# A change to a kernel

A Trainium2 kernel in raw Bass. Each change is traced through the code before it is run; then its result is given, and at the end why.

## The inputs

From the reference program:

~~~python
D_MODEL = 1024
BATCH = 1
SEQ = 512
DEPTH = 2
DEC_BATCH = 8
DEC_SEQ = 4
PAST_LEN = 1024
PAGE_SIZE = 128
W_CONV = D_MODEL // 4
W_POOL = D_MODEL // 4
W_ATTN = D_MODEL - W_CONV - W_POOL
N_HEADS = 8
HEAD_DIM = W_ATTN // N_HEADS
CONV_WIDTH = 3
POOL_WINDOWS = (2, 4, 8, 16)
POOL_GROUP = W_POOL // len(POOL_WINDOWS)
POOL_PREV = max(POOL_WINDOWS) - 1
IDX_HEADS = 8
IDX_DIM = 64
TOPK_MAX = 256
NUM_BUCKETS = 32
MAX_DISTANCE = 128
D_FF = ((8 * D_MODEL // 3 + 127) // 128) * 128
Q_BLOCK = 128
EPS = 1e-6
SPLITS = (W_CONV, W_CONV, W_CONV, W_POOL, W_ATTN, W_ATTN, W_ATTN, IDX_HEADS * IDX_DIM, IDX_DIM, IDX_HEADS)
D_IN = sum(SPLITS)
kernel_name = "hymba_conv_pool_dsa_macaron_step"
_drawn_inputs = setup_inputs
def setup_inputs(seed: int = 0) -> dict:
    key = jax.random.key(seed)
    ks = jax.random.split(key, 32)
    n_pages = PAST_LEN // PAGE_SIZE
    n_used = DEC_BATCH * n_pages
    n_phys = n_used + max(1, n_used // 4)
    f32 = jnp.float32
    def nrm(k, shape, scale=1.0):
        return jax.random.normal(k, shape, f32) * scale
    def gain(k, shape):
        return 1.0 + 0.01 * jax.random.normal(k, shape, f32)
    page_table = jax.random.permutation(ks[7], n_phys)[:n_used].reshape(DEC_BATCH, n_pages).astype(jnp.int32)
    return {
        'x_prompt': nrm(ks[0], (BATCH, SEQ, D_MODEL)),
        'x_sample': nrm(ks[1], (DEC_BATCH, DEC_SEQ, D_MODEL)),
        'cache_k': nrm(ks[2], (DEPTH, n_phys, PAGE_SIZE, N_HEADS, HEAD_DIM)),
        'cache_v': nrm(ks[3], (DEPTH, n_phys, PAGE_SIZE, N_HEADS, HEAD_DIM)),
        'cache_kidx': nrm(ks[4], (DEPTH, n_phys, PAGE_SIZE, IDX_DIM)),
        'state_conv': nrm(ks[5], (DEPTH, DEC_BATCH, CONV_WIDTH - 1, W_CONV)),
        'state_pool': nrm(ks[6], (DEPTH, DEC_BATCH, POOL_PREV, W_POOL)),
        'page_table': page_table,
        'norm_ffn1': gain(ks[8], (DEPTH, D_MODEL)),
        'ffn1_gate': nrm(ks[9], (DEPTH, D_MODEL, D_FF), D_MODEL ** -0.5),
        'ffn1_up': nrm(ks[10], (DEPTH, D_MODEL, D_FF), D_MODEL ** -0.5),
        'ffn1_down': nrm(ks[11], (DEPTH, D_FF, D_MODEL), D_FF ** -0.5),
        'norm_mix': gain(ks[12], (DEPTH, D_MODEL)),
        'w_in': nrm(ks[13], (DEPTH, D_MODEL, D_IN), D_MODEL ** -0.5),
        'conv_w': nrm(ks[14], (DEPTH, CONV_WIDTH, W_CONV), 0.5),
        'pool_w': nrm(ks[15], (DEPTH, len(POOL_WINDOWS), POOL_GROUP, POOL_GROUP), POOL_GROUP ** -0.5),
        'pool_scale': gain(ks[16], (DEPTH, W_POOL)),
        'w_o': nrm(ks[17], (DEPTH, D_MODEL, D_MODEL), D_MODEL ** -0.5),
        'norm_ffn2': gain(ks[18], (DEPTH, D_MODEL)),
        'ffn2_gate': nrm(ks[19], (DEPTH, D_MODEL, D_FF), D_MODEL ** -0.5),
        'ffn2_up': nrm(ks[20], (DEPTH, D_MODEL, D_FF), D_MODEL ** -0.5),
        'ffn2_down': nrm(ks[21], (DEPTH, D_FF, D_MODEL), D_FF ** -0.5),
        'rel_bias': nrm(ks[22], (NUM_BUCKETS, N_HEADS), 0.5),
        'norm_final': gain(ks[23], (D_MODEL,)),
    }
def setup_inputs(seed=0):
    import zlib
    import numpy as np
    out = dict(_drawn_inputs(seed))
    spreads = {}
    factors = {'norm_ffn1': 4.194,
     'norm_mix': 2.67,
     'pool_scale': 8.0,
     'norm_ffn2': 8.0,
     'norm_final': 5.796}
    for name, (base, spread) in spreads.items():
        noise = np.random.default_rng([zlib.crc32(name.encode()), seed]).standard_normal(out[name].shape)
        drawn = base * np.exp(spread * noise) if base else spread * noise
        out[name] = __import__('jax').numpy.asarray(drawn.astype(out[name].dtype))
    for name, factor in factors.items():
        out[name] = (out[name] * factor).astype(out[name].dtype)
    return out
~~~

## The kernel

This version passes the check below. Parts that the changes do not touch are left out, as marked.

~~~python
from contextlib import ExitStack
import numpy as np
import concourse.bass as bass
from concourse import mybir
F32 = mybir.dt.float32
F32R = mybir.dt.float32r
I32 = mybir.dt.int32
ACT = mybir.ActivationFunctionType
ALU = mybir.AluOpType
ds = bass.ds
P = 128
D, SEQ, DEPTH, DB, DT, PAST, PAGE = 1024, 512, 2, 8, 4, 1024, 128
DFF, NH, HD, IH, ID = 2816, 8, 64, 8, 64
WC, WP, WA = 256, 256, 512
NPG = PAST // PAGE
TOK = SEQ + DB * DT
HT = TOK // 2
KC = D // P
FB = DFF // 256
EPS = 1e-6
TOPK_P, TOPK_S = 128, 256
LS = PAST + 8
# ... lines 23 to 29 left out
RAW_SLOTS, SPLIT_SLOTS = 3, 6
# ... lines 31 to 50 left out
    pb, ph, pt = p // 32, p % 32 // 4, p % 4
# ... lines 52 to 73 left out
    b = np.where(n < 16, n, np.minimum(large, 31))
    assert (b[dist >= FAR] == 31).all()
    return (np.arange(32)[:, None] == b[None, :]).astype(np.float32)
Z_TILES = ['KI', 'WI', 'QI0', 'QI1', 'QI2', 'QI3',
# ... lines 78 to 86 stand in the diff
STEPS = VFIRST + 16
TICK_AT = {s: t for t, s in enumerate((2, 3, 5, 6, 8, 9, 10, 11, 12, 13, 14, 15, 16, 18, 19, 21, 22, 24))}
QB_OF = lambda n: QB - 1 - n // 4
PTR_AT = {10: 0, 18: 1}
# ... lines 91 to 120 left out
KSLOT = [(2, 0, 1, 3)[u % 4] for u in range(16)]
VSLOT = [0, 1, 0, 1, 4, 2, 3, 0, 5, 1, 2, 3, 5, 0, 2, 1]
# ... lines 123 to 143 left out
def trunk(nc, a):
    ctx = ExitStack()
    with ctx:
        sem_n = [0]
        def sem(name):
            sem_n[0] += 1
            return ctx.enter_context(nc.semaphore(name))
# ... lines 151 to 161 left out
        h_hi = at("h_hi", [P, KC, TOK], r_hhi, F32R)
        h_lo = at("h_lo", [P, KC, TOK], r_hlo, F32R)
# ... lines 164 to 183 left out
        w_hi = at("w_hi", [P, SPLIT_SLOTS, 1024], r_whi, F32R)
        w_lo = at("w_lo", [P, SPLIT_SLOTS, 1024], r_wlo, F32R)
# ... lines 186 to 203 left out
        ki = at("ki", [P, TOK], r_ki)
        wi = at("wi", [P, TOK], r_wi)
# ... lines 206 to 223 left out
        kidxT = [at(f"kidxT{r}", [P, LS], o) for r, o in enumerate((r_vn, r_vn + LS * 4, r_ws, r_pb + 2720))]
        bias_s = at("bias_s", [P, LS], region(LS * 4))
        cst = at("cst", [P, NCONST], region(NCONST * 4))
        rms = at("rms", [P, TOK], r_pb)
# ... lines 228 to 253 left out
        halves = lambda ap: ap.rearrange("p (a b) -> p a b", a=2)
        WOFF = {1: 0, 2: 2 * P, 3: 5 * P}
        ps = ctx.enter_context(nc.psum_tensor("ps", [P, 8, 512], F32))
        pair = lambda p, rows=P, n=HT: ps[0:rows, 2 * p:2 * p + 2, 0:n]
# ... lines 258 to 262 left out
        tiles = sem("tiles")
        x_updates = sem("x_updates")
        sq_done, ssum_done = sem("sq_done"), sem("ssum_done")
        sum_mm, root_done, rms_done = sem("square_sum_mm"), sem("rms_root_done"), sem("rms_done")
        final_mm, final_root, final_rms = sem("final_sum_mm"), sem("final_root_done"), sem("final_rms_done")
        gr_done, up_done = sem("gate_scaled_done"), sem("up_scaled_done")
# ... lines 269 to 274 stand in the diff
        s_in, s_rel, s_oh, s_scr = sem("start_loads"), sem("rel_bias_loaded"), sem("onehots_loaded"), sem("bias_scratch")
        s_xrow = [sem(f"xrow{t}") for t in range(5)]
        zeroed, relx_done, tp_done = sem("zeroed"), sem("relx_done"), sem("tp_done")
        vecs_done, st_loaded, pw_loaded, st_done = sem("vecs_done"), sem("st_loaded"), sem("pw_loaded"), sem("st_done")
        z_done, wt_done, relu_done, iacc_done = sem("z_done"), sem("wt_done"), sem("relu_done"), sem("iacc_done")
        kidx_loaded = sem("kidx_loaded")
        kit_done, score_mm, srelu_done, sc_done = sem("kit_done"), sem("score_mm"), sem("srelu_done"), sem("sc_done")
# ... lines 282 to 301 left out
        def hold(eng, who, s, v):
            eng.wait_ge(s, v)
            eng.sem_inc(passed[who], 1)
        def unit0(l, ph):
            return l * U_LAYER + (0, U_FFN, U_FFN + U_MIX)[ph]
        def tile0(l, ph):
            return l * T_LAYER + T_START + (0, T_FFN, T_FFN + T_MIX)[ph]
        def x0(l, ph):
            return l * X_LAYER + X_START + (0, 8 * FB, 8 * FB + 8, X_LAYER)[ph]
        def T(l, name):
# ... lines 312 to 317 stand in the diff
            return l * (16 * (U_LAYER // 3) + twice) + 32 * i + 16 * (before + c // 3 + 1) + (twice if ph else 0)
        TAIL = SEQ - 15
        NEWROWS = DB * DT
# ... lines 321 to 324 left out
        def _(sp):
            def load(l, ph, i, c, dst, src):
                hold(sp, "sp", units_split, unit0(l, ph) + 6 * i + c + 1)
                sp.dma_start(dst, src).then_inc(loaded[c % 3], 16)
            def k_rows(c):
                return raw[:, c % 3, :].rearrange("p (k n) -> p k n", k=KC)
            def index_pages(l, b, pgs):
                for pg in pgs:
                    page = sp.value_load(pt_sb[0:1, ds(b * NPG + pg, 1)], min_val=0, max_val=last_page)
                    sp.dma_start(kipages[:, pg, ds(b, 1), :].rearrange("p o d -> p (o d)"), a['cache_kidx'][l, page, :, :]).then_inc(kidx_loaded, 16)
# ... lines 335 to 447 left out
            for t in range(5):
                sp.wait_ge(y_done[t], 1)
                dst = (a['y_prompt'][0, t * P:(t + 1) * P, :] if t < 4 else a['y_sample'].rearrange("b t d -> (b t) d"))
                sp.dma_start(dst, yst[0:rows_of(t), t, :]).then_inc(s_y[t % 2], 16)
            sp.wait_ge(s_y[0], 48)
            sp.wait_ge(s_y[1], 32)
            for out in (out_k, out_v):
                sp.wait_ge(out[0], DEPTH * 48)
                sp.wait_ge(out[1], DEPTH * 32)
            sp.wait_ge(out_small, 16 + DEPTH * 16 * OUT_SMALL)
            sp.wait_ge(out_tail, DEPTH * 16 * OUT_TAIL)
        @block.scalar
        def _(act):
            def hi(l, ph, i, c, n=1024, slot_free=None):
                if slot_free is not None:
                    act.wait_ge(tiles, slot_free)
                act.wait_ge(loaded[c % 3], raw_loads(l, ph, i, c))
                act.activation(w_hi[:, c % 6, 0:n], raw[:, c % 3, 0:n], ACT.Copy).then_inc(units_hi, 1)
            def square(k, c):
                if c >= 3:
                    act.wait_ge(ssum_done, k * (KC - 1) + c - 2)
                slot = 1 + c % 2 if c else 0
                act.activation(sq[:, slot, :], xT[:, c, :], ACT.Square).then_inc(sq_done, 1)
            def split_x(l, ph, xready):
                k = norm_no(l, ph)
                for c in range(KC):
                    act.wait_ge(x_updates, xready - (KC - 1 - c))
                    act.activation(h_hi[:, c, :], xT[:, c, :], ACT.Copy, scale=gain(l, ph, c)).then_inc(hhi_done, 1)
# ... lines 476 to 485 stand in the diff
                    act.activation(yT[:, c, :], xT[:, c, :], ACT.Copy, scale=gain(DEPTH, 0, c)).then_inc(hhi_done, 1)
                    square(3 * DEPTH, c)
# ... lines 488 to 496 stand in the diff
            def ffn(l, f):
                ph = 2 * f
                t0, s0 = tile0(l, ph), (l * 2 + f) * 2 * FB
                def silu_of(i, m):
                    act.wait_ge(gr_done, s0 + 2 * i + m + 1)
                    act.activation(silu[:, m, :], silu[:, m, :], ACT.Silu).then_inc(silu_done, 1)
                def act_high(i, buf):
                    for m in range(2):
                        act.wait_ge(gu_done, s0 + 2 * i + m + 1)
                        act.activation(act_hi[:, buf, m, :], gated[:, m, :], ACT.Copy).then_inc(acthi_done, 1)
                root(norm_no(l, ph), 3)
                hi(l, ph, 0, 3)
# ... lines 509 to 537 left out
            act.wait_ge(x_updates, X_START)
            for c in range(KC):
                act.activation(h_hi[:, c, :], xT[:, c, :], ACT.Copy, scale=gain(0, 0, c)).then_inc(hhi_done, 1)
                if c in (1, 2):
                    hi(0, 0, 0, c - 1)
            hi(0, 0, 0, 2)
            act.wait_ge(tiles, 7)
            act.activation(far_sb[:, :], ps[0:NH, 4, 0:1], ACT.Copy, scale=-1.0).then_inc(tp_done, 1)
            act.wait_ge(tp_done, 2)
            act.activation(tp_sb[:, P - 1:NTP], ps[0:NH, 4, 0:NTN], ACT.Identity, bias=far_sb[:, 0:1]).then_inc(tp_done, 1)
            for c in range(KC):
# ... lines 549 to 575 stand in the diff
                for j in range(2):
                    zdst |= {n + str(j): cz[:, q, :] for q, n in enumerate(('CG', 'XIN', 'BG', 'U'))}
                def z(name):
                    act.wait_ge(tiles, T(l, name))
                    act.activation(halves(zdst[name]), pair(Z_PAIR[Z_NO[name]]), ACT.Copy, scale=zscale.get(name, 1.0)).then_inc(z_done, 1)
                def hi_m(c):
                    prev = c - 6
                    name = ('KI' if prev < 2 else Z_TILES[max(prev - 2, 1)] if prev < 28 else f'WO{prev - 28}')
                    hi(l, 1, 0, c, slot_free=T(l, name))
                def hi_o(c):
                    if c < 30:
                        act.wait_ge(sout_mm, l * 16 + 8)
                        hi(l, 1, 0, c)
                    elif c < 34:
                        act.wait_ge(sout_mm, l * 16 + (15, 16)[(c - 30) // 2])
                        hi(l, 1, 0, c)
                    else:
                        hi(l, 1, 0, c, slot_free=T(l, f'WO{c - 34}'))
                def z_with_hi(first, last, ahead=4):
                    for n in range(first, last):
                        if n + ahead < 6:
                            hi(l, 1, 0, n + ahead)
                        else:
                            hi_m(n + ahead)
                        z(Z_TILES[n])
                def prompt_relu(n):
                    L = (2 + n % 3) * P
                    act.wait_ge(tiles, T(l, f'IS{n}'))
                    if n >= 2:
                        act.wait_ge(iacc_done, l * 27 + 2 * (n - 1))
                    act.activation(prelu[:, n % 2, :, 0:L], pair(2 + n % 2, P, L), ACT.Relu, scale=ID ** -0.5).then_inc(relu_done, 1)
# ... lines 607 to 613 stand in the diff
                for n in range(3, 6):
                    prompt_relu(n)
                z_with_hi(5, 6)
# ... lines 617 to 622 left out
                z_with_hi(6, 7)
                act.wait_ge(tiles, T(l, 'SC'))
                for dst in (work_s, keep_s):
                    act.activation(dst[:, :].rearrange("p (a b) -> p a b", a=2), ps[0:64, 0:2, 0:LH // 2], ACT.Copy).then_inc(sc_done, 1)
                def tail(j):
                    act.wait_ge(tiles, T(l, f'TL{j}'))
                    act.activation(tail_st[:, j, :], ps[0:47, 4, 0:P], ACT.Copy).then_inc(tail_done, 1)
                    act.activation(conv_st[:, j, 0:P], ps[0:6 * DB, 4, P:2 * P], ACT.Copy).then_inc(tail_done, 1)
                    act.activation(conv_st[0:2, j, P:2 * P], ps[0:2, 4, 2 * P:3 * P], ACT.Copy).then_inc(tail_done, 1)
                def pooled(j, p):
                    act.wait_ge(tiles, T(l, f'PM{j}'))
                    act.activation(halves(cat[:, 2 + j, :]), pair(p), ACT.Copy, scale=lvec(l, POOL_SC + j)).then_inc(pm_done, 1)
# ... lines 635 to 639 left out
                act.wait_ge(tiles, T(l, 'KIN'))
                act.activation(ki_st[:, 0:4, :], ps[:, 5, 0:4 * ID].rearrange("p (t d) -> p t d", d=ID), ACT.Copy).then_inc(kin_done, 1)
                act.activation(ki_st[0:NEWROWS, 4, :], ps[0:NEWROWS, 5, 4 * ID:5 * ID], ACT.Copy).then_inc(kin_done, 1)
# ... lines 643 to 649 left out
                for t in range(5):
                    act.wait_ge(tiles, T(l, f'NT{t}'))
                    act.activation(vn[0:rows_of(t), t, :], ps[0:rows_of(t), NT_BANK[t] + 1, :], ACT.Copy).then_inc(vn_done, 1)
                def from_ring(name, dst, n=512):
                    act.wait_ge(tiles, T(l, name))
                    act.activation(dst, ps[:, RING_BANKS[RING_NO[name] % NRB], 0:n], ACT.Copy).then_inc(ring_act, 1)
                def attention_out(m):
                    act.wait_ge(tiles, T(l, f'PO{m}'))
# ... lines 658 to 660 left out
                    act.activation(cat[:, 4 + m % 4, P * QB_OF(m):P * QB_OF(m) + P], ps[:, 7, 0:P], ACT.Copy).then_inc(po_done, 1)
                for s in range(STEPS):
# ... lines 663 to 672 left out
                    if t >= 2:
                        if t >= 3:
                            act.wait_ge(tiles, T(l, f'PO{t - 3}'))
# ... lines 676 to 691 left out
                    if s in CAT_AT:
# ... lines 693 to 697 left out
                        act.activation(cat_hi(c), cat[:, c, :], ACT.Copy).then_inc(cathi_done, 1)
# ... lines 699 to 703 left out
                for c in range(4, KC):
                    act.activation(cat_hi(c)[:, 0:SEQ], cat[:, c, 0:SEQ], ACT.Copy).then_inc(cathi_done, 1)
                act.wait_ge(ring_dve, (l + 1) * RING_D)
                act.activation(h_hi[:, 4:8, SEQ:TOK], cat[:, 4:8, SEQ:TOK], ACT.Copy).then_inc(cathi_done, 1)
# ... lines 708 to 711 left out
                act.wait_ge(tiles, T(l, 'WO7'))
                split_x(l, 2, x0(l, 2))
                ffn(l, 1)
                if l + 1 < DEPTH:
                    for c in range(3):
                        hi(l + 1, 0, 0, c, slot_free=tile0(l, 2) + 12 * (FB - 2) + (7, 8, 16)[c])
                    split_x(l + 1, 0, x0(l + 1, 0))
            final_x(x0(DEPTH, 0))
# ... lines 720 to 723 left out
            for t in (0, 2, 4):
                act.wait_ge(tiles, T_START + DEPTH * T_LAYER + 1 + t)
                b0 = 2 * (t % 3)
                act.activation(yst[0:rows_of(t), t, :].rearrange("p (a b) -> p a b", a=2), ps[0:rows_of(t), b0:b0 + 2, :], ACT.Copy,
                               scale=rtok[0:rows_of(t), t:t + 1]).then_inc(y_done[t], 1)
        @block.gpsimd
        def _(pool):
# ... lines 731 to 747 stand in the diff
                        lo(l, ph, j, c)
                for c in range(U_FFN - 2, U_FFN):
                    lo(l, ph, 0, c)
            pool.memset(pw[:, :, :], 0.0).then_inc(zeroed, 1)
            pool.sem_inc(units_split, RAW_SLOTS)
            for l in range(DEPTH):
# ... lines 754 to 761 left out
                def conv_products(j):
# ... lines 763 to 769 left out
                    pool.tensor_tensor(ucx_new[:, :, 2:6], new(cz[:, 0, SEQ:TOK], DT), new(cz[:, 1, SEQ:TOK], DT), ALU.mult).then_inc(ucx_done, 1)
# ... lines 771 to 802 left out
                def pool_diff(j):
                    u, (d, m, w) = cz[:, 3, :], pb
                    link(pool.tensor_scalar(m[:, 15:NPX], w[:, 15:NPX], cst[:, CO['rwin'] + j:CO['rwin'] + j + 1], None, ALU.mult))
                    link(pool.tensor_tensor(m[:, 15:31], w[:, 15:31], cst[:, CO['rcnt'] + 16 * j:CO['rcnt'] + 16 * j + 16], ALU.mult))
# ... lines 807 to 816 stand in the diff
                lo(l, 1, 0, 15)
                conv_sum(0, 1)
                lo(l, 1, 0, 16)
                windows(0, 0)
                lo(l, 1, 0, 17)
                hold(pool, "pool", units_split, unit0(l, 1) + 18 + RAW_SLOTS)
                windows(0, 1)
                lo(l, 1, 0, 18)
                pool_diff(0)
                lo(l, 1, 0, 19)
                for c in range(20, 28):
                    lo(l, 1, 0, c)
# ... lines 829 to 846 left out
                for t in range(DT):
                    pool.dma_start(a['pool_sample'].rearrange("l b t (j c) -> l b t j c", c=P)[l, :, 11 + t, :, :],
                                 tail_st[15 + t:15 + t + 4 * DB - 3:4, :, :]).then_inc(out_tail, 16)
                for t in range(2):
                    pool.dma_start(a['conv_sample'].rearrange("l b t (j c) -> l b t j c", c=P)[l, :, t, :, :],
                                 conv_st[4 + t:4 + t + 6 * DB - 5:6, :, 0:P]).then_inc(out_tail, 16)
                pool.dma_start(a['conv_prompt'].rearrange("l b t (j c) -> l (b t) j c", c=P)[l, :, :, :], conv_st[0:2, :, P:2 * P]).then_inc(out_tail, 16)
                def natural_rows(name, t, rows, out):
                    dst = (a[name + '_prompt'].rearrange("l b s h d -> l (b s) (h d)")[l, t * P:(t + 1) * P, :] if t < 4
                           else a[name + '_sample'].rearrange("l b s h d -> l (b s) (h d)")[l, :, :])
                    pool.dma_start(dst, rows).then_inc(out[t % 2], 16)
# ... lines 858 to 864 left out
                for c in range(28, 36):
                    lo(l, 1, 0, c)
# ... lines 867 to 869 left out
        def _(dve):
# ... lines 871 to 873 left out
                    dve.wait_ge(ssum_done, k * (KC - 1) + c - 1)
                dve.tensor_tensor(sq[:, 0, :], sq[:, 0, :], sq[:, 1 + c % 2, :], ALU.add).then_inc(ssum_done, 1)
            def recip(k):
# ... lines 877 to 885 stand in the diff
                    dve.tensor_tensor(normed[:, c % 4, :], xT[:, c, :], rms[:, :], ALU.mult).then_inc(normed_done, 1)
                    if c % 2:
# ... lines 888 to 895 stand in the diff
                ph = 2 * f
                t0, s0, xb = tile0(l, ph), (l * 2 + f) * 2 * FB, x0(l, ph)
                nxt = (l, 1) if f == 0 else (l + 1, 0)
                recip(norm_no(l, ph))
                dve.wait_ge(rms_done, norm_no(l, ph) + 1)
                def gate_up(i, tile, again=True):
                    def up(m):
                        if again:
                            dve.wait_ge(act_ready, s0 + 2 * i + m - 1)
                        dve.wait_ge(tiles, tile + 2 + m)
                        dve.tensor_tensor(halves(gated[:, m, :]), pair(2 + m), halves(rms[:, :]), ALU.mult).then_inc(up_done, 1)
                        dve.wait_ge(silu_done, s0 + 2 * i + m + 1)
                        dve.wait_ge(up_done, s0 + 2 * i + m + 1)
                        dve.tensor_tensor(gated[:, m, :], gated[:, m, :], silu[:, m, :], ALU.mult).then_inc(gu_done, 1)
                    for m in range(2):
                        if again:
                            dve.wait_ge(gu_done, s0 + 2 * i + m - 1)
                        dve.wait_ge(tiles, tile + m)
                        dve.tensor_tensor(halves(silu[:, m, :]), pair(m), halves(rms[:, :]), ALU.mult).then_inc(gr_done, 1)
                    up(0)
                    up(1)
                def act_low(i, buf):
                    for m in range(2):
                        dve.wait_ge(acthi_done, s0 + 2 * i + m + 1)
                        dve.tensor_tensor(act_lo[:, buf, m, :], gated[:, m, :], act_hi[:, buf, m, :].bitcast(F32), ALU.subtract).then_inc(act_ready, 1)
                def add_chunk(i, tile, c):
                    dve.wait_ge(x_updates, xb + 8 * i)
                    dve.wait_ge(tiles, tile + c)
                    dve.scalar_tensor_tensor(halves(xT[:, c, :]), pair(c % 4), 0.5, halves(xT[:, c, :]), ALU.mult, ALU.add).then_inc(x_updates, 1)
# ... lines 925 to 930 left out
                        add_chunk(j, t0 + 12 * j + 9, c)
                with dve.Fori(0, (FB - 1) // 2) as jj:
                    step(2 * jj, 1)
# ... lines 934 to 940 stand in the diff
                add_square(norm_no(*nxt), KC - 1)
            dve.memset(epsb[:, :], EPS).then_inc(zeroed, 1)
            dve.memset(tp_sb[:, 0:P - 1], 0.0).then_inc(tp_done, 1)
# ... lines 944 to 949 left out
            for t in range(5):
                dve.wait_ge(tiles, t + 1 + t // 4)
                r = rows_of(t)
                if t == 4:
                    dve.tensor_copy(vecs[:, :], ps[:, 2, 0:DEPTH * 32 + 8]).then_inc(vecs_done, 1)
                dve.tensor_copy(xT[:, :, t * P:t * P + r].rearrange("p (a c) n -> p a c n", a=2),
                                ps[:, 2 * (t % 4):2 * (t % 4) + 2, :].rearrange("p a (c n) -> p a c n", n=P)[:, :, :, 0:r]).then_inc(x_updates, 1)
            dve.wait_ge(vecs_done, 1)
            dve.wait_ge(x_updates, X_START)
            for c in range(KC):
                dve.wait_ge(hhi_done, c + 1)
                dve.scalar_tensor_tensor(h_lo[:, c, :], xT[:, c, :], gain(0, 0, c), h_hi[:, c, :].bitcast(F32),
                                         ALU.mult, ALU.subtract).then_inc(h_odd if c % 2 else h_ready, 1)
            dve.wait_ge(tiles, 8)
            dve.tensor_copy(bias_s[:, PAST - FAR:LS], ps[:, 5, 0:NBS]).then_inc(zeroed, 1)
            dve.tensor_copy(bias_s[:, 0:PAST - FAR], ps[:, 5, 0:1].to_broadcast([P, PAST - FAR])).then_inc(zeroed, 1)
            for c in range(1, KC):
                add_square(0, c)
            dve.wait_ge(zeroed, 4)
# ... lines 969 to 975 stand in the diff
                    for e in range(2):
                        r = slice(64 * e, 64 * e + 64)
                        dve.tensor_copy(kidxT[n][r, PAST:PAST + DT], ki[r, SEQ + DT * (2 * n + e):SEQ + DT * (2 * n + e + 1)]).then_inc(wt_done, 1)
                dve.wait_ge(tiles, T(l, 'WA'))
                dve.tensor_scalar(wi_nat[:, :, :], ps[:, 4, 0:4 * P].rearrange("p (t r) -> p t r", t=4)[:, :, P - IH:P], IH ** -0.5, None, ALU.mult).then_inc(wt_done, 1)
                def add_scores(n):
# ... lines 982 to 984 left out
                    for e in range(2):
                        w = wi_nat[:, qb, 2 * c + e:2 * c + e + 1]
                        dve.wait_ge(relu_done, l * 12 + n + 1)
                        if c == e == 0:
                            dve.tensor_scalar(work, prelu[:, n % 2, e, 0:L], w, None, ALU.mult).then_inc(iacc_done, 1)
                        else:
                            dve.wait_ge(iacc_done, l * 27 + 2 * n + e)
                            dve.scalar_tensor_tensor(work, prelu[:, n % 2, e, 0:L], w, work, ALU.mult, ALU.add).then_inc(iacc_done, 1)
# ... lines 993 to 995 left out
                dve.wait_ge(tiles, T(l, 'WT'))
# ... lines 997 to 1003 left out
                for g in range(2):
                    dve.tensor_tensor(wsel[:, g, :], ps[:, 1, 0:32], C('own_query', n=32, off=32 * g), ALU.mult).then_inc(wt_done, 1)
# ... lines 1006 to 1012 left out
                for dst in (work_s, keep_s):
                    dve.memset(dst[0:32, PAST // 2:LH], TAKEN).then_inc(masks_done, 1)
# ... lines 1015 to 1170 left out
                dve.tensor_tensor(h_hi[:, 0:4, SEQ:TOK], cat[:, 4:8, SEQ:TOK], h_hi[:, 4:8, SEQ:TOK].bitcast(F32), ALU.subtract).then_inc(cat_ready, 1)
                for c in range(KC):
                    dve.wait_ge(tiles, T(l, f'WO{c}'))
                    dve.tensor_tensor(halves(xT[:, c, :]), pair((c + 2) % 4), halves(xT[:, c, :]), ALU.add).then_inc(x_updates, 1)
# ... lines 1175 to 1184 left out
            for t in (1, 3):
                dve.wait_ge(tiles, T_START + DEPTH * T_LAYER + 1 + t)
                b0 = 2 * (t % 3)
                dve.tensor_scalar(yst[:, t, :].rearrange("p (a b) -> p a b", a=2), ps[:, b0:b0 + 2, :], rtok[:, t:t + 1], None, ALU.mult).then_inc(y_done[t], 1)
        @block.tensor
        def _(pe):
            ones = C('ones')
            def split_ready(l, ph, i, c):
                pe.wait_ge(units_split, unit0(l, ph) + 6 * i + c + 1 + RAW_SLOTS)
            def product(out, w0, w1, xh, xl, first, last):
                for w, x in ((w0, xh), (w0, xl), (w1, xh)):
                    for hf in range(2):
                        ins = pe.matmul(out[:, hf, :], w, x[:, HT * hf:HT * (hf + 1)],
                                        start=first and w is w0 and x is xh, stop=last and w is w1)
                return ins
            def h_chunk(before, k):
                pe.wait_ge(h_odd if k % 2 else h_ready, before // 2 + k // 2 + 1)
            def unit_tile(c, p, ks, wait_h=None, first=True, last=True):
                wh, wl = (w[:, c % 6, 0:P * len(ks)].rearrange("p (k n) -> p k n", k=len(ks)) for w in (w_hi, w_lo))
                for n, k in enumerate(ks):
                    if wait_h is not None:
                        h_chunk(wait_h, k)
                    ins = product(pair(p), wh[:, n, :], wl[:, n, :], h_hi[:, k, :], h_lo[:, k, :],
                                  first and n == 0, last and n == len(ks) - 1)
                return ins
            def square_sum(k, p):
                pe.wait_ge(ssum_done, (k + 1) * (KC - 1))
                for hf in range(2):
                    ins = pe.matmul(pair(p)[:, hf, :], ones, sq[:, 0, HT * hf:HT * (hf + 1)], start=True, stop=True)
# ... lines 1214 to 1220 stand in the diff
                        pe.wait_ge(gr_done if p < 2 else up_done, s0 + 2 * i + p % 2 - 1)
                        pe.wait_ge(x_updates, xb + 8 * i - 11 + p)
                    unit_tile(c, p, range(KC)).then_inc(tiles, 1)
                def down(i, j, c0, buf):
                    split_ready(l, ph, j, c0 + 1)
                    pe.wait_ge(act_ready, s0 + 2 * i + 2)
                    for c in range(KC):
                        p = c % 4
                        if c >= 4 or i is FB - 1:
                            pe.wait_ge(x_updates, xb + 8 * i + c - 3)
                        else:
                            pe.wait_ge(gr_done if p < 2 else up_done, s0 + 2 * i + 3 + p % 2)
                        for m in range(2):
                            wh, wl = (w[:, (c0 + m) % 6, c * P:(c + 1) * P] for w in (w_hi, w_lo))
# ... lines 1235 to 1237 left out
                for k in range(KC):
                    if k == 0 and (l or f):
                        pe.wait_ge(x_updates, xb - 2 if f == 0 else xb)
                    h_chunk(nh, k)
                    for p in range(2):
                        wh, wl = (w[:, p, P * k:P * (k + 1)] for w in (w_hi, w_lo))
# ... lines 1244 to 1253 left out
                pe.wait_ge(root_done, norm_no(l, ph) + 1)
# ... lines 1255 to 1264 left out
            for t in range(5):
                r = rows_of(t)
                if t == 4:
                    pe.wait_ge(s_in, 16 * S_IN)
                    pe.wait_ge(x_updates, 2)
# ... lines 1270 to 1276 left out
            pe.wait_ge(x_updates, 3)
# ... lines 1278 to 1281 left out
            ins.then_inc(tiles, 1)
            pe.wait_ge(x_updates, X_START)
            pe.wait_ge(vecs_done, 1)
# ... lines 1285 to 1320 stand in the diff
                def prompt_scores(n):
                    c, qb, L = n // 3, 1 + n % 3, (2 + n % 3) * P
                    if n == 0:
                        pe.wait_ge(wt_done, l * WT_OPS + 13)
                    if n % 3 == 0:
                        hold(pe, "pe", z_done, l * 26 + 3 + c)
                    if n >= 2:
                        hold(pe, "pe", relu_done, l * 12 + n - 1)
                    for e in range(2):
                        r = slice(64 * e, 64 * e + 64)
                        ins = pe.matmul(ps[:, 4 + 2 * (n % 2) + e, 0:L], qi[r, c, qb * P:(qb + 1) * P], ki[r, 0:L], start=True, stop=True)
                    ins.then_inc(tiles, 1)
                def sample_scores(g):
# ... lines 1334 to 1338 left out
                    for t in range(3):
                        for q in range(4):
                            r = slice(64 * (q % 2), 64 * (q % 2) + 64)
                            ins = pe.matmul(ps[32 * q:32 * q + 32, t, 0:LT], qis[r, 4 * g + q, :], kidxT[2 * g + q // 2][r, LT * t:LT * (t + 1)],
                                            start=True, stop=True)
                    ins.then_inc(score_mm, 1)
                def sample_sums():
                    hold(pe, "pe", srelu_done, l * 2 + 2)
                    for t in range(2):
                        for g in range(2):
                            for e in range(2):
                                at0 = PAST // 2 * e + LH // 2 * t
# ... lines 1351 to 1363 stand in the diff
                pe.wait_ge(z_done, l * 26 + 3)
                z(4)
                for n in range(3, 6):
                    prompt_scores(n)
                pe.wait_ge(z_done, l * 26 + 4)
                z(5)
                prompt_scores(6)
                hold(pe, "pe", z_done, l * 26 + 6)
                pe.matmul(ps[:, 1, 0:NEWROWS], C('head_of'), wi[:, SEQ:TOK], start=True, stop=True)
# ... lines 1373 to 1397 left out
                for n in range(7, 18):
# ... lines 1399 to 1402 left out
                    else:
                        pe.wait_ge(z_done, l * 26 + n - 3)
# ... lines 1405 to 1444 left out
                def key_unit(u):
                    slot = KSLOT[u]
# ... lines 1447 to 1452 left out
                def sample_logits(u):
                    g, pg = u // NPG, u % NPG
# ... lines 1455 to 1490 left out
                def values(v):
                    g, pg, slot = v // NPG, v % NPG, VSLOT[v]
# ... lines 1493 to 1565 left out
                def out_part(n, ks):
                    wh, wl = (w[:, (28 + n) % 6, :].rearrange("p (k n) -> p k n", k=KC) for w in (w_hi, w_lo))
# ... lines 1568 to 1583 left out
                for n in range(2, 8):
                    split_ready(l, 1, 0, 28 + n)
                    if n >= 4:
                        pe.wait_ge(x_updates, x0(l, 1) + n - 3)
                    out_part(n, range(KC)).then_inc(tiles, 1)
                ffn(l, 1)
            def final_turn(t):
                r = rows_of(t)
                if t >= 3:
                    pe.wait_ge(y_done[t - 3], 1)
# ... lines 1594 to 1600 stand in the diff
                final_turn(t)
            pe.wait_ge(ssum_done, (3 * DEPTH + 1) * (KC - 1))
            for t in range(5):
                ins = pe.matmul(ps[0:rows_of(t), 6, t:t + 1], sq[:, 0, P * t:P * t + rows_of(t)], ones[:, 0:1], start=True, stop=True)
# ... lines 1605 to 1610 left out
_OUTS = [('y_prompt', (1, SEQ, D)), ('y_sample', (DB, DT, D)),
         ('k_prompt', (DEPTH, 1, SEQ, NH, HD)), ('v_prompt', (DEPTH, 1, SEQ, NH, HD)), ('kidx_prompt', (DEPTH, 1, SEQ, ID)),
         ('conv_prompt', (DEPTH, 1, 2, WC)), ('pool_prompt', (DEPTH, 1, 15, WP)),
         ('k_sample', (DEPTH, DB, DT, NH, HD)), ('v_sample', (DEPTH, DB, DT, NH, HD)), ('kidx_sample', (DEPTH, DB, DT, ID)),
# ... lines 1615 to 1632 left out
~~~

## The check

Each version is built for the chip and then run in the instruction-level simulator with its race detector on. The run must end, and the outputs must be finite and agree with the reference within bounds. A version can fail by a data race, a semaphore race, a deadlock, NaN or inf, wrong values, a read of memory that it has not written, or a refusal by the build. The simulator fills memory that was never written with NaN and refuses most reads of bytes that still belong to an earlier tile. The race detector takes semaphore waits and drains, with what follows from them, as order. Queue order serves between TensorE's matmuls and transposes, except in the row-tile case below; on another engine it does not order a compute instruction's write after an earlier compute instruction's read, whatever the distance. It also counts as data races, when nothing orders them, two engines on one PSUM bank and 32-partition quadrant, reads included; two matmuls from different row tiles of one tiling mode into one bank and quadrant; and two Pool instructions in which different Q7 cores both read or both write the same 16 partitions, the cores being counted from each operand's start partition. A wait on an engine's compute instruction covers its earlier compute instructions. Most reads of SBUF or PSUM bytes last written under another tensor's name are refused, padding included.

## Change 1, to the kernel above

~~~diff
--- before.py
+++ after.py
@@ -78,9 +78,9 @@
            'CG0', 'XIN0', 'BG0', 'U0', 'Q0', 'Q1', 'Q2', 'Q3', 'K0', 'K1', 'K2', 'K3',
            'CG1', 'XIN1', 'BG1', 'U1', 'V0', 'V1', 'V2', 'V3']
 Z_NO = {n: i for i, n in enumerate(Z_TILES)}
-Z_PAIR = [2, 3, 0, 1, 0, 1] + [n % 4 for n in range(6, 26)]
+Z_PAIR = [0, 1, 0, 1, 0, 1] + [n % 4 for n in range(6, 26)]
 NT_BANK = (0, 2, 6, 4, 2)
-MIX = ['KIT0', 'KIT1', 'ST', 'KIT2', 'KIT3'] + Z_TILES[:3] + ['WA', 'QI1', 'IS0', 'IS1', 'IS2', 'QI2', 'IS3', 'IS4', 'IS5', 'QI3']
+MIX = Z_TILES[:2] + ['ST', 'KIT0', 'KIT1', 'KIT2', 'KIT3', 'QI0', 'WA', 'QI1', 'IS0', 'IS1', 'IS2', 'QI2', 'IS3', 'IS4', 'IS5', 'QI3']
 MIX += ['IS6', 'WT'] + [f'IS{n}' for n in range(7, 12)] + ['CG0', 'SC'] + Z_TILES[7:18] + ['TL0', 'KIN', 'PM0'] + Z_TILES[18:]
 MIX += ['TL1'] + [f'NT{n}' for n in range(5)]
 KSTEPS, VFIRST = 16, 11
@@ -269,6 +269,7 @@
         normed_done, hhi_done, h_ready = sem("normed_done"), sem("hhi_done"), sem("h_ready")
         gained = sem("gained")
         h_odd = sem("h_odd_ready")
+        ki_chunk, kiwi_done = sem("ki_wi_chunk_mm"), sem("ki_wi_scaled_done")
         silu_done, gu_done = sem("silu_done"), sem("gu_done")
         acthi_done, act_ready = sem("acthi_done"), sem("act_ready")
         s_ident, s_cst = sem("identity_loaded"), sem("constants_loaded")
@@ -312,6 +313,10 @@
             return tile0(l, 1) + MIX_NO[name] + 1
         def norm_no(l, ph):
             return l * 3 + ph
+        def split_no(l, part):
+            return l * 4 + part
+        RAW, NORMED = 1, 2
+        FFN_SPLIT = {0: 0, 2: 3}
         def raw_loads(l, ph, i, c):
             twice = 16 if c % 3 < 2 else 0
             before = (0, U_FFN, U_FFN + U_MIX)[ph] // 3
@@ -476,10 +481,6 @@
                     if c % 2:
                         act.activation(normed[:, c // 2, :], xT[:, c, :], ACT.Copy, scale=gain(l, ph, c)).then_inc(gained, 1)
                     square(k, c)
-            def squares(k, xready):
-                for c in range(KC):
-                    act.wait_ge(x_updates, xready - (KC - 1 - c))
-                    square(k, c)
             def final_x(xready):
                 for c in range(KC):
                     act.wait_ge(x_updates, xready - (KC - 1 - c))
@@ -488,9 +489,10 @@
             def root(k, p):
                 act.wait_ge(sum_mm, k + 1)
                 act.activation(halves(rms[:, :]), pair(p), ACT.Sqrt, scale=1.0 / D, bias=epsb[:, 0:1]).then_inc(root_done, 1)
-            def split_h(l, ph):
-                for c in range(KC):
+            def split_h(l, ph, chunks):
+                for c in chunks:
                     act.wait_ge(normed_done, l * KC + c + 1)
+                    act.wait_ge(ki_chunk, l * KC + c + 1)
                     act.activation(h_hi[:, c, :], normed[:, c % 4, :], ACT.Copy, scale=gain(l, ph, c)).then_inc(hhi_done, 1)
                     if c % 2:
                         act.activation(normed[:, c % 4, :], normed[:, c % 4, :], ACT.Copy, scale=gain(l, ph, c)).then_inc(gained, 1)
@@ -549,27 +551,30 @@
                 square(0, c)
             for l in range(DEPTH):
                 ffn(l, 0)
-                for c in range(3):
-                    hi(l, 1, 0, c, 512, slot_free=tile0(l, 0) + 12 * (FB - 2) + (7, 8, 16)[c])
-                squares(norm_no(l, 1), x0(l, 1))
+                for c in range(4):
+                    hi(l, 1, 0, c, 512, slot_free=tile0(l, 0) + 12 * (FB - 2) + (7, 8, 16, 16)[c])
+                split_x(l, 1, x0(l, 1))
+                hi(l, 1, 0, 4)
                 root(norm_no(l, 1), 2)
+                hi(l, 1, 0, 5)
                 def index_keys(r):
                     act.wait_ge(tiles, T(l, f'KIT{r}'))
                     if r == 3:
                         act.wait_ge(s_scr, 16 * DB)
-                    act.activation(kidxT[r][:, 0:PAST].rearrange("p (a b) -> p a b", a=2), pair(r % 2, P, 512), ACT.Copy).then_inc(kit_done, 1)
+                    act.activation(kidxT[r][:, 0:PAST].rearrange("p (a b) -> p a b", a=2), pair(2 + r % 2, P, 512), ACT.Copy).then_inc(kit_done, 1)
+                split_h(l, 1, range(5))
                 if l:
                     hold(act, "act", out_v[0], l * 48)
                     hold(act, "act", out_v[1], l * 32)
                 act.wait_ge(tiles, T(l, 'ST'))
                 act.activation(states[:, :, :], ps[:, 6:8, 0:136], ACT.Copy).then_inc(st_done, 1)
                 index_keys(0)
-                index_keys(1)
-                hi(l, 1, 0, 3, 512)
-                split_h(l, 1)
-                index_keys(2)
-                index_keys(3)
-                zdst = {'KI': ki[:, :], 'WI': wi[:, :]}
+                for r in range(1, 4):
+                    split_h(l, 1, (4 + r,))
+                    index_keys(r)
+                act.wait_ge(kiwi_done, 2 * (l + 1))
+                act.sem_inc(z_done, 2)
+                zdst = {}
                 zscale = {f'Q{c}': SCALE for c in range(4)}
                 for c in range(4):
                     zdst |= {f'QI{c}': qi[:, c, :], f'Q{c}': qT[:, c, :], f'K{c}': kT[:, c, :], f'V{c}': v_sb[:, c, :]}
@@ -607,7 +612,7 @@
                 def sample_relu(g):
                     act.wait_ge(score_mm, l * 2 + g + 1)
                     act.activation(srelu[:, g, :, :], ps[:, 0:3, 0:LT], ACT.Relu, scale=ID ** -0.5).then_inc(srelu_done, 1)
-                z_with_hi(0, 4)
+                z_with_hi(2, 4)
                 for n in range(3):
                     prompt_relu(n)
                 z_with_hi(4, 5)
@@ -731,17 +736,17 @@
             def lo(l, ph, i, c, n=1024):
                 hold(pool, "pool", units_hi, unit0(l, ph) + 6 * i + c + 1)
                 pool.tensor_tensor(w_lo[:, c % 6, 0:n], raw[:, c % 3, 0:n], w_hi[:, c % 6, 0:n].bitcast(F32), ALU.subtract).then_inc(units_split, 1)
-            def low_odd(l, ph):
-                k = norm_no(l, ph)
+            def low_odd(l, part):
+                k = split_no(l, part)
                 for c in range(1, KC, 2):
                     hold(pool, "pool", gained, (k - 1) * (KC // 2) + c // 2 + 1)
-                    slot = c % 4 if ph == 1 else c // 2
+                    slot = c % 4 if part == NORMED else c // 2
                     pool.tensor_tensor(h_lo[:, c, :], normed[:, slot, :], h_hi[:, c, :].bitcast(F32), ALU.subtract).then_inc(h_odd, 1)
             def ffn(l, ph):
                 for c in range(3):
                     lo(l, ph, 0, c)
                 if l or ph:
-                    low_odd(l, ph)
+                    low_odd(l, FFN_SPLIT[ph])
                 lo(l, ph, 0, 3)
                 with pool.Fori(0, FB - 1) as j:
                     for c in range(4, 10):
@@ -807,10 +812,14 @@
                     link(pool.tensor_tensor(d[:, 0:SEQ], m[:, 15:15 + SEQ], u[:, 0:SEQ], ALU.subtract))
                     pool.tensor_tensor(new(d[:, SEQ:TOK], DT), new(m[:, 15 + SEQ:NPX], 19)[:, :, 15:19], new(u[:, SEQ:TOK], DT), ALU.subtract).then_inc(d_done, 1)
                     hold(pool, "pool", d_done, l * 2 + j + 1)
-                for c in range(14):
-                    if c == 4:
-                        low_odd(l, 1)
-                    lo(l, 1, 0, c, 512 if c < 4 else 1024)
+                for c in range(4):
+                    lo(l, 1, 0, c, 512)
+                low_odd(l, RAW)
+                lo(l, 1, 0, 4)
+                lo(l, 1, 0, 5)
+                low_odd(l, NORMED)
+                for c in range(6, 14):
+                    lo(l, 1, 0, c)
                 conv_products(0)
                 lo(l, 1, 0, 14)
                 conv_sum(0, 0)
@@ -877,9 +886,10 @@
                 dve.wait_ge(root_done, k + 1)
                 dve.reciprocal(rms[:, :], rms[:, :]).then_inc(rms_done, 1)
             def norm(l):
-                k = norm_no(l, 1)
-                recip(k)
-                dve.wait_ge(rms_done, k + 1)
+                k = split_no(l, NORMED)
+                recip(norm_no(l, 1))
+                dve.wait_ge(rms_done, norm_no(l, 1) + 1)
+                dve.wait_ge(h_odd, k * (KC // 2))
                 for c in range(KC):
                     if c >= 4:
                         dve.wait_ge(h_odd if c % 2 else h_ready, k * (KC // 2) + c // 2 - 1)
@@ -888,8 +898,12 @@
                         dve.wait_ge(hhi_done, k * KC + c)
                         dve.scalar_tensor_tensor(h_lo[:, c - 1, :], normed[:, (c - 1) % 4, :], gain(l, 1, c - 1), h_hi[:, c - 1, :].bitcast(F32),
                                                  ALU.mult, ALU.subtract).then_inc(h_ready, 1)
+                    if c == 5:
+                        for n, dst in enumerate((ki, wi)):
+                            dve.wait_ge(tiles, T(l, Z_TILES[n]))
+                            dve.tensor_tensor(halves(dst[:, :]), pair(Z_PAIR[n]), halves(rms[:, :]), ALU.mult).then_inc(kiwi_done, 1)
             def low_x(l, ph, c):
-                dve.wait_ge(hhi_done, norm_no(l, ph) * KC + c + 1)
+                dve.wait_ge(hhi_done, split_no(l, (0, RAW, 3)[ph]) * KC + c + 1)
                 dve.scalar_tensor_tensor(h_lo[:, c, :], xT[:, c, :], gain(l, ph, c), h_hi[:, c, :].bitcast(F32),
                                          ALU.mult, ALU.subtract).then_inc(h_ready, 1)
             def ffn(l, f):
@@ -934,7 +948,7 @@
                     step(2 * jj + 1, 0)
                 for c in range(KC):
                     add_chunk(FB - 1, t0 + T_FFN - 7, c)
-                    if nxt[1] == 0 and nxt[0] < DEPTH and c % 2:
+                    if nxt[0] < DEPTH and c % 2:
                         low_x(*nxt, c - 1)
                     if c >= 2:
                         add_square(norm_no(*nxt), c - 1)
@@ -969,7 +983,7 @@
             for l in range(DEPTH):
                 ffn(l, 0)
                 norm(l)
-                hold(dve, "dve", z_done, l * 26 + 1)
+                hold(dve, "dve", kiwi_done, 2 * (l + 1))
                 hold(dve, "dve", kit_done, (l + 1) * 4)
                 for n in range(4):
                     dve.memset(kidxT[n][:, PAST + DT:LS], 0.0).then_inc(wt_done, 1)
@@ -1214,7 +1228,7 @@
                 ins.then_inc(sum_mm, 1)
             def ffn(l, f):
                 ph = 2 * f
-                s0, xb, nh = (l * 2 + f) * 2 * FB, x0(l, ph), norm_no(l, ph) * KC
+                s0, xb, nh = (l * 2 + f) * 2 * FB, x0(l, ph), split_no(l, FFN_SPLIT[ph]) * KC
                 def up_tile(i, j, c, p):
                     split_ready(l, ph, j, c)
                     if i is not None:
@@ -1285,36 +1299,41 @@
             for l in range(DEPTH):
                 ffn(l, 0)
                 def index_keys(r):
-                    if r < 2:
-                        pe.wait_ge(x_updates, x0(l, 1) - 3 + r)
+                    if r == 0:
+                        pe.wait_ge(root_done, norm_no(l, 1) + 1)
+                    elif r == 1:
+                        pe.wait_ge(st_done, l + 1)
                     else:
                         pe.wait_ge(kit_done, l * 4 + r - 1)
                     for pg in range(NPG):
-                        ins = pe.transpose(ps[:, 2 * (r % 2) + pg // 4, P * (pg % 4):P * (pg % 4) + P],
+                        ins = pe.transpose(ps[:, 4 + 2 * (r % 2) + pg // 4, P * (pg % 4):P * (pg % 4) + P],
                                            kipages[:, pg, 2 * r:2 * r + 2, :].rearrange("p b d -> p (b d)"), ident)
                     ins.then_inc(tiles, 1)
-                hold(pe, "pe", kidx_loaded, (l + 1) * 16 * NPG * DB)
-                index_keys(0)
-                index_keys(1)
-                square_sum(norm_no(l, 1), 2)
+                pe.wait_ge(x_updates, x0(l, 1) - 2)
+                for k in range(KC):
+                    q, m = k // 4, k % 4
+                    if m == 0:
+                        split_ready(l, 1, 0, 2 + q)
+                    h_chunk(split_no(l, RAW) * KC, k)
+                    for n in range(2):
+                        wh, wl = (w[:, 2 * n + q, P * m:P * (m + 1)] for w in (w_hi, w_lo))
+                        ins = product(pair(Z_PAIR[n]), wh, wl, h_hi[:, k, :], h_lo[:, k, :], k == 0, k == KC - 1)
+                        if k == KC - 1:
+                            ins.then_inc(tiles, 1)
+                    if k < KC - 1:
+                        ins.then_inc(ki_chunk, 1)
+                    else:
+                        pe.sem_inc(ki_chunk, 1)
+                    if k == 1:
+                        square_sum(norm_no(l, 1), 2)
                 hold(pe, "pe", st_loaded, (l + 1) * 32)
                 for j in range(2):
                     pe.transpose(ps[:, 6 + j, 0:120], srow[0:120, 0, j * P:(j + 1) * P], ident[0:120, 0:120])
                     ins = pe.transpose(ps[:, 6 + j, 120:136], srow[0:16, 1, j * P:(j + 1) * P], ident[0:16, 0:16])
                 ins.then_inc(tiles, 1)
-                index_keys(2)
-                index_keys(3)
-                pe.wait_ge(st_done, l + 1)
-                for q in range(2):
-                    split_ready(l, 1, 0, 2 + q)
-                    for m in range(4):
-                        k = 4 * q + m
-                        h_chunk(norm_no(l, 1) * KC, k)
-                        for n in range(2):
-                            wh, wl = (w[:, 2 * n + q, P * m:P * (m + 1)] for w in (w_hi, w_lo))
-                            ins = product(pair(2 + n), wh, wl, h_hi[:, k, :], h_lo[:, k, :], k == 0, k == KC - 1)
-                            if k == KC - 1:
-                                ins.then_inc(tiles, 1)
+                hold(pe, "pe", kidx_loaded, (l + 1) * 16 * NPG * DB)
+                for r in range(4):
+                    index_keys(r)
                 def z(n):
                     split_ready(l, 1, 0, n + 2)
                     unit_tile(n + 2, Z_PAIR[n], range(KC)).then_inc(tiles, 1)
@@ -1351,13 +1370,18 @@
                                 ins = pe.matmul(ps[32 * e:32 * e + 32, t, 0:LH // 2], wsel[:, g, :],
                                                 srelu[:, g, :, :].rearrange("p a b -> p (a b)")[:, at0:at0 + LH // 2], start=g == 0, stop=g == 1)
                     ins.then_inc(tiles, 1)
+                def z_normed(n):
+                    split_ready(l, 1, 0, n + 2)
+                    pe.wait_ge(kiwi_done, l * 2 + n - 1)
+                    unit_tile(n + 2, Z_PAIR[n], range(KC), wait_h=split_no(l, NORMED) * KC).then_inc(tiles, 1)
+                z_normed(2)
                 pe.wait_ge(kit_done, l * 4 + 3)
-                z(2)
                 hold(pe, "pe", z_done, l * 26 + 2)
                 for t in range(4):
                     ins = pe.transpose(ps[:, 4, P * t:P * (t + 1)], wi[:, P * t:P * (t + 1)], ident)
                 ins.then_inc(tiles, 1)
                 pe.wait_ge(kit_done, l * 4 + 4)
+                pe.wait_ge(kiwi_done, l * 2 + 2)
                 z(3)
                 for n in range(3):
                     prompt_scores(n)
@@ -1594,7 +1618,7 @@
                 else:
                     pe.wait_ge(x_updates, x0(DEPTH, 0) - 3 + t)
                 for c in range(KC):
-                    pe.wait_ge(hhi_done, 3 * DEPTH * KC + c + 1)
+                    pe.wait_ge(hhi_done, 4 * DEPTH * KC + c + 1)
                     ins = pe.transpose(ps[0:r, 2 * (t % 3) + c // 4, P * (c % 4):P * (c % 4) + P], yT[:, c, t * P:t * P + r], ident)
                 ins.then_inc(tiles, 1)
             for t in range(3):
~~~

### Trace

1. Hunks in order.
- `Z_PAIR` starts 0,1,0,1; `MIX` puts KI, WI, ST ahead of the KIT tiles.
- New semaphores `ki_chunk`, `kiwi_done`.
- `split_no` (four splits a layer), `RAW`, `NORMED`, `FFN_SPLIT`.
- ACT: `squares` removed; `split_h` takes chunks and waits `ki_chunk`; the mixer start uses `split_x`, earlier `hi` for units 3 to 5, `index_keys` in `pair(2 + r % 2)`, `sem_inc(z_done, 2)`; `z_with_hi(2, 4)`.
- Pool: `low_odd` by split number, run twice in the mixer.
- DVE: `norm` waits `h_odd` and writes `ki`, `wi` from PSUM times `rms`; `low_x` also for the mixer; hold on `kiwi_done`.
- PE: KI/WI on unnormalised h first, square sum after k=1, ST, then KIT in banks 4 to 7, `z_normed(2)`; final wait `4 * DEPTH * KC`.

2. Split counts. Layer 0 FFN 1 gives four `h_ready` and four `h_odd`, no `gained`. Each later split gives 4, 4 and 4. RAW of layer 0 is k=1: `low_odd` waits gained (1-1)*4+1 for chunk 1, which is right; `h_chunk(8, 0)` waits 8//2+1=5, the first RAW even chunk. NORMED is k=2: gained 4+1. FFN 2 is 3, layer 1 FFN 1 is 4. The final split begins after 4*2*8=64 `hhi_done`, matching the new wait. `low_x` indexes `(0, RAW, 3)[ph]`, consistent. `square` keeps `norm_no`, since there is still one square sum a norm.

3. Weight slots. In the FFN's last loop trip (step 9), units 58 to 61 feed tiles 113 to 116 and units 62, 63 (slots 2, 3) feed the down tiles ending at 124. The new slot 3 wait is 12*9+16=124, which fits. Unit 4 takes slot 4, last read by the final down (tiles to 132); `hi(l, 1, 0, 4)` follows `split_x`, whose last wait needs every x update, so those tiles are over. Unit 5 likewise. `z_with_hi(2, 4)` then issues `hi_m(6)` and `hi_m(7)`: units run on with none doubled, and both wait T(KI), whose weights sit in slots 0 and 1.

4. Can `split_x(l, 1)` overwrite `h_hi` under the FFN? Chunk 0 waits the first update of the last down, tile 125, later than all gate and up tiles, and down reads the activations. `h_lo` by `low_x` comes after `hhi_done`. No overlap.

5. Does DVE's `low_x` inside the add loop block? At c=5 it needs `h_hi` chunk 4; ACT must pass `square(3)`, needing one add, done by DVE at c=2. The `hi` of units 0 to 3 goes first: unit 3's raw load needs Pool's `lo(0)`, which comes after Pool's FFN work. The SP lines deciding when that load is issued are left out; nothing printed stops it.

6. PSUM of the start. Pairs 0 and 1 (banks 0 to 3) held down chunks 4 and 5; `x_updates >= x0(l, 1) - 2` means six updates, so both are read. The square sum goes to banks 4, 5 after all seven `ssum_done`, which need all eight updates. ST in 6, 7 is later on PE. KIT0 in 4, 5 waits `root_done`; KIT1 in 6, 7 waits `st_done`; KIT2 and KIT3 wait `kit_done` +1 and +2. QI0 into pair 0 waits `kiwi_done` l*2+1, QI1 into pair 1 waits l*2+2. WA in bank 4 waits `kit_done` +3. IS0 (banks 4, 5) waits wt 13: four memsets, eight copies, then WA's read. IS1 (6, 7) is after `kit_done` +4. QI2 in pair 0 waits `z_done` 3 and QI3 in pair 1 waits 4. No two engines meet in a bank.

7. Reuse of `h_hi`, `h_lo` and `normed`. DVE's first `normed` write waits `h_odd` k*4, so Pool has read every RAW odd slot. ACT's chunk c waits `ki_chunk` l*8+c+1. For c=0 to 4 that increment is on the last matmul of the chunk, so both halves and both tiles are read. `h_lo` even chunks follow `hhi_done`, odd ones `gained`, both after that wait.

8. The eighth increment is `pe.sem_inc(ki_chunk, 1)`, not attached to a matmul. The Trainium skill's PSUM page says a sequencer-only increment can fire while the matmul is in flight. Does chunk 7 overwrite under the reads? ACT reaches `split_h(l, 1, (7,))` only after `index_keys(2)`, which waits T(KIT2), and even chunk 5 is after T(KIT0). Those tiles come after WI's last matmul, so chunks 5, 6 and 7 are ordered without the semaphore.

9. Could that bare increment meet an earlier wait, say 5 while only four chunks are done? It stands behind 48 products and the h waits for chunk 7, but no wait for the matmuls. On the chip's account an overtaking is conceivable if the later matmuls are still queued. The check states that queue order serves between TensorE instructions and that a wait covers an engine's earlier ones; under that, the increment follows the seventh. It stays the residual doubt.

10. Cycles. Pool: `lo` 0 to 3, RAW odd, `lo` 4, 5, NORMED odd. ACT issues `hi(4)` before root and `hi(5)` before `split_h`, so Pool reaches NORMED in time for DVE's c=5 wait on `h_odd` k*4+1. DVE then handles chunk 4 (ACT's `range(5)` covers it) and waits KI and WI tiles; besides `x_updates` and `ssum_done`, met by then, PE needs only RAW chunks and units 2, 3 for them. After that c=6, 7 go, while ACT alternates KIT reads and chunks 5 to 7. ACT's chunk 7 needs `normed` c=7, which needs `h_odd` for chunk 3, done. PE's KIT waits are met by ACT. No cycle appears.

11. `ki`, `wi`: DVE reads one PSUM tensor and `rms`, legal. (gain*x)W times rms is the former value by linearity. `rms` spans 2176 bytes, and `kidxT[3]` begins 2720 bytes in, so they are disjoint. Readers: PE through `z_done` 2, which ACT raises only after `kiwi_done`; DVE through its own hold. What else lives at `r_ki` and `r_wi` is left out; the earlier write is not closed by printed lines.

12. `z_done` still counts 26: two from `sem_inc`, 24 from `z`. Values in layer 1 rest on layer 0's being long complete.

13. Weighing: no certain fault found. The riskiest access is NORMED `h_hi` over RAW operands still in use, closed by `act.wait_ge(ki_chunk, l * KC + c + 1)` for early chunks and T(KIT0) for the rest. The bare `ki_chunk` increment comes next, as a semaphore race, then unseen aliasing. The forecast is a pass.

Verdict before the run: it passes the check (chance of passing: 66 in 100).

### Result

The version failed with a semaphore race.

~~~text
SemaphoreRace: PE (I-10850) increments semaphore 122:ki_wi_chunk_mm from 7 to 8 and is not ordered after Activation (I-4088)'s wait for it >= 3, which can be met by PE (I-10783) (incremented it to 3) and also by this update: on hardware the wait may pass after either.
~~~

## Trying a fix

Step 9 raised this fault: `pe.sem_inc(ki_chunk, 1)`, PE's step from 7 to 8, can meet ACT's wait for 3 (`c` = 2, layer 0) before the third increment, matmul-attached. Queue order covers the matmul completions here, not the bare increment. Waiting for WI's tile orders the increment after all seven.

~~~diff
--- before.py
+++ after.py
@@ -1324,4 +1324,5 @@
                         ins.then_inc(ki_chunk, 1)
                     else:
+                        pe.wait_ge(tiles, T(l, 'WI'))
                         pe.sem_inc(ki_chunk, 1)
                     if k == 1:
~~~

WI's last matmul increments `tiles`, and its completion covers the seven counted ones, so the eighth increment follows them. The wait needs only work PE has already issued, so it adds no cycle, and every count stays. `act.sem_inc(z_done, 2)` already follows a wait for `kiwi_done`. The weight against is a second fault that the first one hid, such as aliasing of `ki`, `wi` or `normed` in left-out lines. Chance of passing: 80 in 100.

The patched version passed the check.

The run confirms that the bare increment now has its order, and the check found no second fault behind it; the patched version was not run on a chip. The patch cures the fault and keeps every count. It gives up issuing the ST transposes while WI's last products are in flight. Moving the increment behind the existing `st_done` wait in `index_keys(1)` should also do; no run tested that.

## Why change 1 failed

For a wait for at least a count, an increment it did not count is safe when ordered after the wait or after the increments that were counted; for ACT's wait for 3 the eighth increment was ordered after neither. The PSUM page of the Trainium skill says that a trailing sequencer increment waits for dispatch, not for completion. Before the change this start wrote each `h_hi` chunk once, with no raw operands to overwrite.

By the skill's rule a chip may mis-signal too. Whether data would suffer is unclear (not run): chunks 0 and 1 are also ordered by the square sum that ACT's `root` waits for, and chunks 5 to 7 by the KIT tiles, while for chunks 2 to 4 the increment would have to overtake at least the 36 matmuls of chunks 5 to 7.

The trace in hindsight. Step 9 raised the right question and closed it wrongly: "under that, the increment follows the seventh." It stretched the order between TensorE instructions, and the rule that a wait covers an engine's earlier ones, to `pe.sem_inc`. Step 8 had already cited the page that says otherwise, but it settled only that the data of chunks 5 to 7 was safe, not which waits the stray count could satisfy.

Step 7's inference, from an increment that "is on the last matmul of the chunk" to operands already read, therefore fails as well for chunks 2 to 4: the wait counts a value, and the unattached increment can supply it. Step 13 repeats it when it calls the access closed by that wait "for early chunks". Printed beside each other, `ins.then_inc(ki_chunk, 1)` and `else: pe.sem_inc(ki_chunk, 1)` showed two kinds of increment on one semaphore with ACT waits at lower values.

Step 9's "48 products" holds only as a count of operand pairs: eight chunks and two tiles make 16 `product` calls of three pairs each, 96 matmuls.

To carry over. When a change adds a bare `sem_inc` to a semaphore that the same compute engine's instructions, here matmuls, also increment on completion, check every lower-valued wait on it: the bare increment can be counted before the instructions ahead of it complete, unless something orders it after those waits or after the increments they count.
